# A change to a kernel

A Trainium2 kernel in Tile. Each change is traced through the code before it is run; then its result is given, and at the end why.

## The inputs

From the reference program:

~~~python
D_MODEL = 1024
BATCH = 1
SEQ = 256
DEPTH = 2
DEC_BATCH = 8
DEC_SEQ = 1
PAST_LEN = 256
PAGE_SIZE = 128
BRANCH_WIDTH = D_MODEL // 2
N_BRANCH = 3
GLA_HEADS = 4
GLA_DV = BRANCH_WIDTH // GLA_HEADS
GLA_DK = GLA_DV // 2
GLA_GATE_RANK = 16
GLA_GATE_NORMALIZER = 16.0
GLA_CHUNK = 64
GLA_NORM_EPS = 1e-5
MOBA_HEAD_DIM = 64
MOBA_HEADS = BRANCH_WIDTH // MOBA_HEAD_DIM
MOBA_BLOCK = 256
MOBA_TOPK = 3
MOBA_QBLOCK = 128
ROPE_THETA = 10000.0
RWKV_HEAD = 64
RWKV_HEADS = BRANCH_WIDTH // RWKV_HEAD
RWKV_DECAY_RANK = 64
RWKV_A_RANK = 64
RWKV_GATE_RANK = 128
RWKV_DECAY_SCALE = 0.606531
RWKV_GN_EPS = 64e-5
RWKV_PROJ = 3 * BRANCH_WIDTH + RWKV_DECAY_RANK + RWKV_A_RANK + RWKV_GATE_RANK
GLA_COLS = (GLA_HEADS * GLA_DK, GLA_HEADS * GLA_DK, BRANCH_WIDTH, GLA_GATE_RANK, BRANCH_WIDTH)
MOBA_COLS = (BRANCH_WIDTH, BRANCH_WIDTH, BRANCH_WIDTH)
IN_SPLITS = GLA_COLS + MOBA_COLS + (RWKV_PROJ, N_BRANCH * D_MODEL)
IN_PROJ = sum(IN_SPLITS)
D_FF = 4 * D_MODEL
~~~

The reference program's inputs, by name, type and shape:

~~~text
x_prompt: float32 [1, 256, 1024]
x_sample: float32 [8, 1, 1024]
cache_k: float32 [2, 20, 128, 8, 64]
cache_v: float32 [2, 20, 128, 8, 64]
page_table: int32 [8, 2]
state_gla: float32 [2, 8, 4, 64, 128]
state_wkv: float32 [2, 8, 8, 64, 64]
state_shift: float32 [2, 8, 1792]
w_in: float32 [2, 1024, 7952]
b_gate: float32 [2, 3, 1024]
gla_gk_up: float32 [2, 16, 256]
gla_gk_bias: float32 [2, 256]
gla_norm_w: float32 [2, 128]
rwkv_mu: float32 [2, 1792]
rwkv_w0: float32 [2, 512]
rwkv_w_up: float32 [2, 64, 512]
rwkv_a0: float32 [2, 512]
rwkv_a_up: float32 [2, 64, 512]
rwkv_g_up: float32 [2, 128, 512]
rwkv_k_k: float32 [2, 512]
rwkv_k_a: float32 [2, 512]
rwkv_r_k: float32 [2, 8, 64]
rwkv_ln_w: float32 [2, 512]
rwkv_ln_b: float32 [2, 512]
w_branch: float32 [2, 3, 512, 1024]
w_out: float32 [2, 1024, 1024]
ln1_g: float32 [2, 1024]
ln1_b: float32 [2, 1024]
w_up: float32 [2, 1024, 4096]
w_down: float32 [2, 4096, 1024]
ln2_g: float32 [2, 1024]
ln2_b: float32 [2, 1024]
~~~

## The kernel

This version passes the check below. Parts that the changes do not touch are left out, as marked.

~~~python
import math
from contextlib import ExitStack
import numpy as np
import concourse.bass as bass
import concourse.tile as tile
from concourse import mybir
from concourse._compat import with_exitstack
F32 = mybir.dt.float32
F32R = mybir.dt.float32r
I32 = mybir.dt.int32
# ... lines 11 to 16 stand in the diff
NS = 8
N = T + NS
# ... lines 19 to 21 left out
KT = D // 128
PAGE = 128
# ... lines 24 to 34 stand in the diff
               ("b_gate", 24), ("gk_bias", 2), ("gnw", 1), ("ln1_g", 8), ("ln1_b", 8), ("ln2_g", 8), ("ln2_b", 8)):
    PRM[_n] = _o
    _o += _w
NPRM = _o
# ... lines 39 to 45 stand in the diff
def host_consts():
    c = np.zeros((128, NCST), np.float32)
    def put(name, a):
        o, w = CST[name]
        c[:, o:o + w] = a
# ... lines 51 to 74 left out
    put("sin", np.sin(ang.astype(np.float64)))
    sc = np.ones(N)
    sc[0:T:64] = 0.0
    sc[T:] = 0.0
# ... lines 79 to 84 stand in the diff
    nc = tc.nc
    V, A, G, PE, SP = nc.vector, nc.scalar, nc.gpsimd, nc.tensor, nc.sync
    cpool = ctx.enter_context(tc.tile_pool(name="cpool", bufs=1))
# ... lines 88 to 94 stand in the diff
    t2 = ctx.enter_context(tc.tile_pool(name="t2", bufs=NT2))
    pmm = ctx.enter_context(tc.tile_pool(name="pmm", bufs=2, space=PSUM))
    pbk = ctx.enter_context(tc.tile_pool(name="pbk", bufs=6, space=PSUM))
    alpha = (2 * depth) ** 0.25
    HALF = [slice(0, 64), slice(64, 128)]
    def T1(shape, name):
# ... lines 101 to 106 stand in the diff
        PE.matmul(out, l, r, start=start, stop=stop)
    def split(src, hi, lo):
        A.copy(hi, src)
        V.tensor_sub(lo, src, hi.bitcast(F32))
    class Weights:
        def __init__(self):
            self.loaded = self.cut = self.used = 0
            self.st, self.pc = {}, {}
            self.total = depth * NCHUNK
# ... lines 116 to 118 left out
                t = wst.tile([128, 8, 128], F32, tag="st", name="st")
# ... lines 120 to 129 left out
                    wh = wsp.tile([128, 4, 128], F32R, tag="wh", name="wh")
# ... lines 131 to 143 left out
    class Bg:
        def __init__(self):
# ... lines 146 to 155 stand in the diff
    bg = Bg()
    def part(ps, w, base, rh, rl, k0, nk, first=True, last=True):
# ... lines 158 to 195 stand in the diff
    for n_, e_ in enumerate((1e-5, 1e-12, 64e-5)):
        V.memset(eps[:, n_:n_ + 1], e_)
    pt_i = cpool.tile([128, 16], I32, name="pt_i")
    G.dma_start(pt_i, i["page_table"].partition_broadcast(128))
    iot = cpool.tile([128, 1], I32, name="iot")
    G.iota(iot, pattern=[[0, 1]], base=0, channel_multiplier=1)
    idx = []
    def make_idx():
# ... lines 204 to 208 left out
        for l in range(depth):
# ... lines 210 to 212 left out
                V.tensor_scalar(f, f, float(l * rows), None, op0=OP.add)
            t = cpool.tile([128, 16], I32, name=f"idx{l}")
# ... lines 215 to 302 stand in the diff
        wa = lpool.tile([128, W], F32, tag="wa", name="wa")
        gku = lpool.tile([16, 256], F32, tag="gku", name="gku")
        glow_w = lpool.tile([128, KT, 16], F32, tag="glw", name="glow_w")
        glow_h = lpool.tile([128, KT, 16], F32R, tag="glh", name="glow_h")
        glow_l = lpool.tile([128, KT, 16], F32R, tag="gll", name="glow_l")
# ... lines 308 to 313 left out
        SP.dma_start(gku, i["gku"][l])
        SP.dma_start(glow_w, i["glow"][l])
        V.tensor_scalar(half[:, 0:8], P("w0", 0, 8), 0.5, None, op0=OP.mult)
        V.tensor_scalar(half[:, 8:32], P("b_gate", 0, 24), 0.5, None, op0=OP.mult)
# ... lines 318 to 329 stand in the diff
                    PE.transpose(ps[:, m], src[:, m, T:N], ident)
                return ps
            prp, pst = [None] * 4, [None] * 4
            sho = sm.tile([128, 14, 9], F32, tag="sho", name="sho")
# ... lines 334 to 342 left out
                    V.scalar_tensor_tensor(d[:, j], d[:, j], P("mu", 4 * g + j), pr[:, j, 1:N + 1], op0=OP.mult, op1=OP.add)
                G.tensor_copy(sho[:, 4 * g:4 * g + n, :], pr[:, :, T:N + 1])
            def rwkv():
# ... lines 346 to 369 left out
                    V.tensor_tensor_scan(Gc[:, m], C("scan"), sg[:, m], 0.0, op0=OP.mult, op1=OP.add)
# ... lines 371 to 376 left out
                wS = sm.tile([128, 4, NS], F32, tag="wS", name="wS")
# ... lines 378 to 387 left out
                kx = pst[1]
                yield
                k7 = slot([128, 4, N], "k7")
                sqs = []
                for m in range(4):
                    V.tensor_scalar(k7[:, m], a7[:, m], P("k_a", m), ka1[:, m:m + 1], op0=OP.mult, op1=OP.add)
                    sq = T1([128, N], "sq")
# ... lines 395 to 417 stand in the diff
                while pst[0] is None:
                    yield
                r7 = pst[0]
# ... lines 421 to 448 left out
                V.tensor_scalar(Dg, Mt[:, :, :, 0:16], C("rm", 0, 1), None, op0=OP.mult)
                for k in range(1, 4):
                    V.scalar_tensor_tensor(Dg, Mt[:, :, :, 16 * k:16 * k + 16], C("rm", k, k + 1), Dg, op0=OP.mult, op1=OP.add)
# ... lines 452 to 464 left out
                v7 = pst[2]
                yield
                for m in range(4):
                    ps = bank([128, N], "bo")
                    mm(ps, C("bones"), rks[m])
# ... lines 470 to 493 stand in the diff
                for j in range(15):
                    tmp = T1([128, 15 - j, j + 1], "tmp")
                    V.tensor_tensor(tmp, Mb[:, j + 1:16, j:j + 1].to_broadcast([128, 15 - j, j + 1]),
                                    Tb[:, 0, j:j + 1, 0:j + 1].to_broadcast([128, 15 - j, j + 1]), op=OP.mult)
# ... lines 498 to 502 left out
                SP.dma_start(td.rearrange("b q z i j -> (b q) (z i j)"), Tb.rearrange("q z i j -> q (z i j)"))
                TZ = T2([128, 2, 16, 16], "TZ")
                for b in range(8):
# ... lines 506 to 540 stand in the diff
                    for z, t in ((0, Tt), (1, Zt)):
                        (V.tensor_scalar if z else G.tensor_scalar)(
                            t[:, :, :, 16 * k:16 * k + 16], TZ[:, z].rearrange("r (c p) j -> r c p j", c=4), C("rm", k, k + 1), None, op0=OP.mult)
# ... lines 544 to 659 left out
                ds = []
                for m in range(4):
                    ps = bank([128, N], "gm")
                    mm(ps, C("bones"), ys[:, m])
                    d = T1([128, N], "gd")
                    V.scalar_tensor_tensor(d, ps, -1.0 / 64, ys[:, m], op0=OP.mult, op1=OP.add)
                    sq = T1([128, N], "sq")
# ... lines 667 to 685 stand in the diff
                    V.tensor_tensor(ys[:, m], d, ps, op=OP.mult)
# ... lines 687 to 691 left out
            for m in order:
                g = m // 4
# ... lines 694 to 724 stand in the diff
            def gla():
                zb = T2([128, 2, N], "zb")
                az = T2([128, 2, N], "az")
# ... lines 728 to 738 left out
                    V.tensor_tensor_scan(Gg[:, m], C("scan"), zb[:, m], 0.0, op0=OP.mult, op1=OP.add)
# ... lines 740 to 814 left out
                os_ = gv
# ... lines 816 to 828 left out
                for hp in range(2):
                    for q in range(2):
                        bs = slice(4 * q, 4 * q + 4)
                        S0 = T2([128, 4, 128], "gS0")
# ... lines 833 to 843 left out
                        pso = bank([128, 4, 2], "gos")
# ... lines 845 to 847 left out
                sqs = []
                for h in range(4):
                    sq = T1([128, N], "sq")
# ... lines 851 to 867 stand in the diff
            gla_ready = []
            gla_gen = gla()
# ... lines 870 to 881 stand in the diff
                    ps = bank([128, N], "rot")
                    mm(ps, C("rot"), t[:, m])
                    u = T1([128, N], "rsn")
                    V.tensor_tensor(u, ps, C("sin"), op=OP.mult)
                    G.tensor_tensor(t[:, m], t[:, m], C("cos"), op=OP.mult)
# ... lines 887 to 897 stand in the diff
                while "mk" not in moba_ready:
# ... lines 899 to 902 left out
                om = mq
                qx = [T2([128, 16, 32], f"qx{e}") for e in range(2)]
# ... lines 905 to 908 left out
                for h2 in range(2):
                    f = HALF[h2]
                    for e in range(2):
                        bs = slice(T + 4 * e, T + 4 * e + 4)
                        for m in range(4):
# ... lines 914 to 920 stand in the diff
                SP.dma_start(o["v"][l], mv)
                vtm = [T2([128, 512], "vtm") for _ in range(2)]
# ... lines 923 to 931 left out
                pss = bank([128, 2], "ssn")
                for e in range(2):
                    mm(pss[:, e:e + 1], qk[:, e].rearrange("p c j -> p (c j)"), ones[:, 0:1])
# ... lines 935 to 949 stand in the diff
                    V.copy_predicated(sc[:, e, 0:256], gs[:, e, 0:1].bitcast(I32).to_broadcast([128, 256]), pss)
                V.tensor_reduce(gs[:, :, 1], sc, axis=AX.X, op=OP.max)
# ... lines 952 to 964 left out
                spt = T2([128, 2, 2, 128], "spt")
                A.copy(spt, ps)
                pow_ = bank([128, 2, 4, 32], "pow")
                mm(pow_, ones, dg)
                for h2 in range(2):
                    f = HALF[h2]
# ... lines 971 to 989 stand in the diff
                        ps = bank([128, 3, 128], "pT")
                        for q in range(3):
                            PE.transpose(ps[:, q], ex[h2][:, q * 128:(q + 1) * 128], ident)
# ... lines 993 to 1003 left out
                for m in range(4):
                    ex = []
                    for h2 in range(2):
# ... lines 1007 to 1012 left out
                        e_ = T2([128, 384], "e_")
# ... lines 1014 to 1030 left out
            bg.add(moba_gen)
            proj(mk, 4)
# ... lines 1033 to 1057 stand in the diff
                            w = weights.next()
# ... lines 1059 to 1102 stand in the diff
    out = {}
    x = np.concatenate([v["x_prompt"].reshape(T, D), v["x_sample"].reshape(NS, D)], 0)
    out["xt"] = f(x.T.reshape(KT, 128, N).transpose(1, 0, 2))
# ... lines 1106 to 1148 left out
def kernel(**inputs):
# ... lines 1150 to 1156 left out
    for n, a in lay.items():
        arrays[f"in_{n}"] = a
        ins[n] = nc.dram_tensor(f"in_{n}", a.shape, mybir.dt.from_np(a.dtype), kind="ExternalInput").ap()
# ... lines 1160 to 1166 stand in the diff
    f = np.ascontiguousarray
    y = r["y"].transpose(2, 1, 0).reshape(N, D)
# ... lines 1169 to 1178 left out
~~~

## The check

Each version is built for the chip and then run in the instruction-level simulator with its race detector on. The run must end, and the outputs must be finite and agree with the reference within bounds. A version can fail by a data race, a semaphore race, a deadlock, NaN or inf, wrong values, a read of memory that it has not written, or a refusal by the build. The simulator fills memory that was never written with NaN and refuses most reads of bytes that still belong to an earlier tile. Tile gives a tile its slot at its first write; tiles of one tag take their slots in the order in which the code first writes them, while other ready work may be reordered; a deadlock over slots is found when the kernel is built.

## Change 1, to the kernel above

~~~diff
--- before.py
+++ after.py
@@ -11,6 +11,7 @@
 AF = mybir.ActivationFunctionType
 OP = mybir.AluOpType
 AX = mybir.AxisListType
+ALL = slice(None)
 PSUM = bass.MemoryType.PSUM
 D = 1024
 T = 256
@@ -24,11 +25,12 @@
 KAPPA = 0.606531
 SPLITS = (256, 256, 512, 16, 512, 512, 512, 512, PROJ, 3 * D)
 NCHUNK = 146
-NS4 = 12
+NBIG = 22
 NT1 = 15
 NT2 = 19
 NST = 3
-NWP = 4
+NWP = 6
+ND = 7
 PRM = {}
 _o = 0
 for _n, _w in (("mu", 14), ("w0", 4), ("a0", 4), ("k_k", 4), ("k_a", 4), ("r_k", 4), ("ln_w", 4), ("ln_b", 4),
@@ -39,7 +41,7 @@
 CST = {}
 _o = 0
 for _n, _w in (("ident", 128), ("rot", 128), ("bones", 128), ("mn", 128), ("low", 64), ("lev", 64), ("gla", 128), ("causal", 128), ("db", 8), ("cos", N), ("sin", N),
-               ("scan", N), ("i16", 256), ("rm", 4)):
+               ("scan", N), ("i16", 256), ("rm", 4), ("d8", 8), ("sel4", 4), ("selv", 64), ("ph", 8), ("b32", 32), ("e32", 128), ("e1", 128)):
     CST[_n] = (_o, _w)
     _o += _w
 NCST = _o
@@ -79,6 +81,14 @@
     put("i16", np.eye(16).reshape(1, 256))
     put("rm", (p64[:, None] // 16 == np.arange(4)[None, :]))
     put("scan", sc[None, :])
+    put("d8", p[:, None] % 8 == np.arange(8)[None, :])
+    put("sel4", p[:, None] // 32 == np.arange(4)[None, :])
+    c32 = np.arange(32)[None, :]
+    put("b32", c32 // 16 == p[:, None] // 64)
+    put("e32", (p[:, None] % 16 == 0) & (p[:, None] % 32 // 16 == p[None, :] // 64))
+    put("e1", (p[:, None] % 32 == 0) & (p[None, :] >= 0))
+    put("selv", np.concatenate([c32 == 16 + p[:, None], c32 == 24 + p[:, None]], 1) * (p[:, None] < 8))
+    put("ph", (p[:, None] // 32 * 2 + p[:, None] % 16 // 8 == np.arange(8)[None, :]) & (p[:, None] % 32 < 16))
     return c
 @with_exitstack
 def kernel_body(ctx: ExitStack, tc: tile.TileContext, i, o, depth):
@@ -88,7 +98,7 @@
     lpool = ctx.enter_context(tc.tile_pool(name="lpool", bufs=1))
     wst = ctx.enter_context(tc.tile_pool(name="wst", bufs=NST))
     wsp = ctx.enter_context(tc.tile_pool(name="wsp", bufs=NWP))
-    xp = ctx.enter_context(tc.tile_pool(name="xp", bufs=1))
+    big = ctx.enter_context(tc.tile_pool(name="big", bufs=NBIG))
     dr = ctx.enter_context(tc.tile_pool(name="dr", bufs=1, space=bass.MemoryType.DRAM))
     sm = ctx.enter_context(tc.tile_pool(name="sm", bufs=1))
     t1 = ctx.enter_context(tc.tile_pool(name="t1", bufs=NT1))
@@ -101,6 +111,15 @@
         return t1.tile(shape, F32, tag="t", name=name)
     def T2(shape, name):
         return t2.tile(shape, F32, tag="t", name=name)
+    def slot(shape, name, dt=F32):
+        return big.tile(shape, dt, tag="s", name=name)
+    class Rows:
+        def __init__(self, n, name, dt=F32, width=N):
+            self.t = [slot([128, 4, width], name, dt) for _ in range(n // 4)]
+        def __getitem__(self, at):
+            return self.t[at[1] // 4][at[0], at[1] % 4]
+        def f32(self, k):
+            return self.t[k // 4][:, k % 4].bitcast(F32)
     def bank(shape, name):
         return pbk.tile(shape, F32, tag="bk", name=name)
     def mm(out, l, r, start=True, stop=True):
@@ -146,10 +165,16 @@
             self.gens = []
         def add(self, g):
             self.gens.append(g)
+        def run(self, g):
+            if g is not None:
+                self.gens.insert(0, g)
         def step(self):
             for g in list(self.gens):
                 if next(g, "end") == "end":
                     self.gens.remove(g)
+        def drain(self):
+            while self.gens:
+                self.step()
         def finish(self, g):
             while g in self.gens:
                 self.step()
@@ -158,38 +183,62 @@
         for k in range(nk):
             wh, wl = w[(base + k) // 4]
             a, b = wh[:, (base + k) % 4], wl[:, (base + k) % 4]
-            mm(ps, a, rh[:, k0 + k], first and k == 0, False)
-            mm(ps, a, rl[:, k0 + k], False, False)
-            mm(ps, b, rh[:, k0 + k], False, last and k == nk - 1)
-    def unit(emit, rh, rl):
+            mm(ps, a, rh[ALL, k0 + k], first and k == 0, False)
+            mm(ps, a, rl[ALL, k0 + k], False, False)
+            mm(ps, b, rh[ALL, k0 + k], False, last and k == nk - 1)
+    def unit(emit, x):
         w = weights.next()
-        ps = pmm.tile([128, N], F32, tag="mm", name="ps")
+        rh, rl = x.operand()
+        norm = x.norm if x.early else None
+        if norm:
+            ps = bank([128, N + 2], "ps")
+        else:
+            ps = pmm.tile([128, N], F32, tag="mm", name="ps")
         part(ps, w, 0, rh, rl, 0, 4, True, False)
         bg.step()
         part(ps, w, 4, rh, rl, 4, 4, False, True)
-        emit(ps)
+        if norm:
+            x.early -= 1
+            wgb = sm.tile([128, 2], F32, tag="wgb", name="wgb", bufs=4)
+            A.copy(wgb, ps[:, N:N + 2])
+            bg.add(norm.fix(ps, wgb[:, 0:1], lambda u: emit(u, wgb[:, 1:2])))
+        else:
+            bg.run(emit(ps, None))
         bg.step()
+    def evac(dst, ps, bias):
+        if bias is None:
+            A.copy(dst, ps)
+        else:
+            A.activation(dst, ps, AF.Identity, bias=bias)
+    class Trunk:
+        def __init__(self, h, l, norm=None, early=0):
+            self.h, self.l, self.norm, self.early = h, l, norm, early
+        def operand(self):
+            if self.early:
+                return self.norm.ch, self.norm.cl
+            if self.norm is not None and self.h is None:
+                bg.finish(self.norm.gen)
+                self.h, self.l = self.norm.xh, self.norm.xl
+            return self.h, self.l
     cst = cpool.tile([128, NCST], F32, name="cst")
     def C(name, lo=0, hi=None, p0=0, p1=128):
         b, w = CST[name]
         return cst[p0:p1, b + lo:b + (w if hi is None else hi)]
     ident = C("ident")
-    x0 = xp.tile([128, KT, N], F32, tag="acc", name="x0")
-    xh = xp.tile([128, KT, N], F32R, tag="xh", name="xh")
-    xl = xp.tile([128, KT, N], F32R, tag="xl", name="xl")
+    x0, xh, xl = Rows(KT, "x0"), Rows(KT, "xh", F32R), Rows(KT, "xl", F32R)
     for e in range(4):
-        SP.dma_start(x0[:, 2 * e:2 * e + 2], i["xt"][:, 2 * e:2 * e + 2])
+        SP.dma_start(x0.t[e // 2][:, 2 * (e % 2):2 * (e % 2) + 2], i["xt"][:, 2 * e:2 * e + 2])
         if e == 0:
             weights.load_to(1)
     for k in range(KT):
-        split(x0[:, k], xh[:, k], xl[:, k])
+        split(x0[ALL, k], xh[ALL, k], xl[ALL, k])
         if k == 1:
             weights.cut_to(0)
     SP.dma_start(cst, i["consts"])
+    ones7 = cpool.tile([128, 128], F32, name="ones7")
+    V.memset(ones7, 1.0 / 128)
     onesd = cpool.tile([128, 128], F32, name="onesd")
     V.memset(onesd, 1.0 / D)
-    ones5 = cpool.tile([128, 128], F32, name="ones5")
-    V.memset(ones5, 2.0 / D)
     ones = cpool.tile([128, 128], F32, name="ones")
     V.memset(ones, 1.0)
     eps = cpool.tile([128, 3], F32, name="eps")
@@ -215,88 +264,111 @@
             V.tensor_copy(t, f)
             idx.append(t)
     class LayerNorm:
-        def __init__(self, xh, xl):
-            self.xh, self.xl = xh.bitcast(F32), xl.bitcast(F32)
-            self.s = xp.tile([128, KT, N], F32, tag="acc", name="s")
+        def __init__(self, P, gname, bname, x, mode):
+            self.P, self.gn, self.bn, self.x, self.mode = P, gname, bname, x, mode
+            self.s = Rows(KT, "s")
             self.k = None
+            if mode != "last":
+                self.ch, self.cl = Rows(KT, "ch", F32R, N + 2), Rows(KT, "cl", F32R, N + 2)
+                for e in range(2):
+                    h, lo = self.ch.t[e], self.cl.t[e]
+                    g, b = P(gname, 4 * e, 4), P(bname, 4 * e, 4)
+                    A.mul(h[:, :, N], g, -1.0)
+                    A.copy(h[:, :, N + 1], b)
+                    V.scalar_tensor_tensor(lo[:, :, N], g, -1.0, h[:, :, N].bitcast(F32), op0=OP.mult, op1=OP.subtract)
+                    V.tensor_sub(lo[:, :, N + 1], b, h[:, :, N + 1].bitcast(F32))
         def prepare(self, m):
-            s = self.s[:, m]
-            A.mul(s, self.xh[:, m], alpha)
-            V.scalar_tensor_tensor(s, self.xl[:, m], alpha, s, op0=OP.mult, op1=OP.add)
+            s = self.s[ALL, m]
+            if isinstance(self.x, Rows):
+                A.mul(s, self.x[ALL, m], alpha)
+            else:
+                A.mul(s, self.x.h.f32(m), alpha)
+                V.scalar_tensor_tensor(s, self.x.l.f32(m), alpha, s, op0=OP.mult, op1=OP.add)
             if self.k is not None:
                 G.tensor_tensor(s, s, self.k, op=OP.subtract)
             self.prepared = m + 1
-        def square_sum(self, m, eng):
+        def add(self, m, ps):
+            s = self.s[ALL, m]
+            V.tensor_tensor(s, s, ps, op=OP.add)
+            if m == 0:
+                bg.add(self.shift())
+            else:
+                self.take(m)
+        def take(self, m):
+            s = self.s[ALL, m]
+            if self.mode != "last":
+                h, lo = self.ch[ALL, m][:, 0:N], self.cl[ALL, m][:, 0:N]
+                A.mul(h, s, self.P(self.gn, m))
+                V.scalar_tensor_tensor(lo, s, self.P(self.gn, m), h.bitcast(F32), op0=OP.mult, op1=OP.subtract)
             sq = T1([128, N], "sq")
-            A.activation(sq, self.s[:, m], AF.Square)
+            A.activation(sq, s, AF.Square)
             if m == 0:
+                self.a1 = T1([128, N], "a1")
+                G.tensor_copy(self.a1, s)
                 self.a2 = sq
             else:
-                eng.tensor_tensor(self.a2, self.a2, sq, op=OP.add)
-        def add(self, m, ps):
-            s = self.s[:, m]
-            V.tensor_tensor(s, s, ps, op=OP.add)
-            if m < 4:
-                if m == 0:
-                    self.a1 = T1([128, N], "a1")
-                    G.tensor_copy(self.a1, s)
-                else:
-                    G.tensor_tensor(self.a1, self.a1, s, op=OP.add)
-                if m == 3:
-                    bg.add(self.shift())
-            else:
                 e = V if m == KT - 1 else G
+                e.tensor_tensor(self.a2, self.a2, sq, op=OP.add)
                 e.tensor_tensor(self.a1, self.a1, s, op=OP.add)
-                self.square_sum(m, e)
         def shift(self):
             yield
             pk = bank([128, N], "pk")
-            mm(pk, ones5, self.a1)
+            mm(pk, ones7, self.s[ALL, 0])
             self.k = T1([128, N], "kb")
             A.copy(self.k, pk)
-            self.a1 = T1([128, N], "a1")
             for q in range(self.prepared):
-                s = self.s[:, q]
+                s = self.s[ALL, q]
                 G.tensor_tensor(s, s, self.k, op=OP.subtract)
-                if q > 3:
-                    continue
-                if q == 0:
-                    G.tensor_copy(self.a1, s)
-                else:
-                    G.tensor_tensor(self.a1, self.a1, s, op=OP.add)
-                self.square_sum(q, G)
-        def finish(self, P, gname, bname, more):
+            self.take(0)
+        def fix(self, ps, wg, emit):
+            u = T1([128, N], "u")
+            V.scalar_tensor_tensor(u, self.mu, wg, ps[:, 0:N], op0=OP.mult, op1=OP.add)
+            yield
+            G.tensor_tensor(u, u, self.rs, op=OP.mult)
+            yield
+            yield from emit(u) or ()
+        def finish(self):
+            self.gen = self.normalise()
+            bg.add(self.gen)
+            if self.mode == "last":
+                bg.finish(self.gen)
+        def normalise(self):
             p1 = bank([128, N], "lnm")
             mm(p1, onesd, self.a1)
             p2 = bank([128, N], "lnv")
             mm(p2, onesd, self.a2)
+            mu = self.mu = T1([128, N], "mu")
+            A.copy(mu, p1)
             d2 = T1([128, N], "d2")
             A.activation(d2, p1, AF.Square)
             V.scalar_tensor_tensor(d2, p2, 1e-5, d2, op0=OP.add, op1=OP.subtract)
-            rs = T1([128, N], "rs")
+            rs = self.rs = T1([128, N], "rs")
             A.activation(rs, d2, AF.Sqrt)
             V.reciprocal(rs, rs)
-            nd = T1([128, N], "nd")
-            V.scalar_tensor_tensor(nd, p1, -1.0, rs, op0=OP.mult, op1=OP.mult)
-            if more:
-                xh = xp.tile([128, KT, N], F32R, tag="xh", name="xh")
-                xl = xp.tile([128, KT, N], F32R, tag="xl", name="xl")
-            else:
-                xh = xl = None
+            yield
+            if self.mode == "keep":
+                for _ in range(16):
+                    yield
+            if self.mode == "split":
+                self.xh, self.xl = Rows(KT, "xh", F32R), Rows(KT, "xl", F32R)
             for k in range(KT):
-                s = self.s[:, k]
-                V.tensor_tensor(s, s, rs, op=OP.mult)
-                (G if k % 2 else V).tensor_tensor(s, s, nd, op=OP.add)
-                A.activation(s, s, AF.Identity, scale=P(gname, k), bias=P(bname, k))
-                if more:
-                    split(s, xh[:, k], xl[:, k])
-                else:
+                s = self.s[ALL, k]
+                (G if self.mode == "keep" else V).tensor_tensor(s, s, mu, op=OP.subtract)
+                if self.mode == "keep":
+                    yield
+                    yield
+                (G if self.mode == "keep" or k % 2 else V).tensor_tensor(s, s, rs, op=OP.mult)
+                A.activation(s, s, AF.Identity, scale=self.P(self.gn, k), bias=self.P(self.bn, k))
+                if self.mode == "split":
+                    split(s, self.xh[ALL, k], self.xl[ALL, k])
+                elif self.mode == "last":
                     SP.dma_start(o["y"][:, k], s)
-            return xh, xl
+                yield
+    x = Trunk(xh, xl)
     for l in range(depth):
-        prm = lpool.tile([128, NPRM], F32, tag="prm", name="prm")
+        prm = lpool.tile([128, NPRM], F32, tag="prm", name="prm", bufs=2)
         SP.dma_start(prm, i["prm"][l])
-        def P(name, j=0, n=1):
+        def P(name, j=0, n=1, prm=prm):
             b = PRM[name] + j
             return prm[:, b:b + n]
         gup = lpool.tile([128, W], F32, tag="gup", name="gup")
@@ -318,12 +390,20 @@
         V.tensor_scalar(ka1, P("k_a", 0, 4), -1.0, 1.0, op0=OP.mult, op1=OP.add)
         if l == 0:
             make_idx()
-        with ExitStack() as mix:
-            yp = mix.enter_context(tc.tile_pool(name=f"yp_{l}", bufs=1))
-            pp = mix.enter_context(tc.tile_pool(name=f"pp_{l}", bufs=1))
-            s4 = mix.enter_context(tc.tile_pool(name=f"s4_{l}", bufs=NS4))
-            def slot(shape, name):
-                return s4.tile(shape, F32, tag="s", name=name)
+        if True:
+            def row_norm(sqs, sel, scale, e_):
+                lhs = ones[:, 0:32] if sel == "ones" else C(sel)
+                ps = bank([128, N], "rn")
+                for m in range(4):
+                    mm(ps[32 * m:32 * m + 32], lhs, sqs[m])
+                rs = T1([128, N], "rn")
+                A.activation(rs, ps, AF.Sqrt, bias=eps[:, e_:e_ + 1], scale=scale)
+                V.reciprocal(rs, rs)
+                return rs
+            def spread(rs, sel, m):
+                ps = bank([128, N], "sp")
+                mm(ps, C(sel, p0=32 * m, p1=32 * m + 32), rs[32 * m:32 * m + 32])
+                return ps
             def tok_rows(src, n, name):
                 ps = bank([NS, n, 128], name)
                 for m in range(n):
@@ -395,23 +475,13 @@
                     A.activation(sq, kx[:, m], AF.Square, scale=P("k_k", m))
                     sqs.append(sq)
                 yield
-                rin = slot([128, 4, N], "rin")
-                pss = []
-                for m in range(4):
-                    ps = bank([128, N], "n2")
-                    mm(ps, C("bones"), sqs[m])
-                    pss.append(ps)
-                for m in range(4):
-                    A.activation(rin[:, m], pss[m], AF.Sqrt, bias=eps[:, 1:2])
-                yield
                 G.tensor_tensor(k7, k7, kx, op=OP.mult)
-                V.reciprocal(rin[:, 0:2], rin[:, 0:2])
-                yield
-                V.reciprocal(rin[:, 2:4], rin[:, 2:4])
+                rin = row_norm(sqs, "b32", 1.0, 1)
                 yield
                 kk = slot([128, 4, N], "kk")
                 for m in range(4):
-                    V.scalar_tensor_tensor(kk[:, m], kx[:, m], P("k_k", m), rin[:, m], op0=OP.mult, op1=OP.mult)
+                    ps = spread(rin, "e32", m)
+                    V.scalar_tensor_tensor(kk[:, m], kx[:, m], P("k_k", m), ps, op0=OP.mult, op1=OP.mult)
                 yield
                 b7 = slot([128, 4, N], "b7")
                 V.tensor_tensor(b7, kk, a7, op=OP.mult)
@@ -470,24 +540,28 @@
                     V.tensor_tensor(bon[:, m], ps, v7[:, m], op=OP.mult)
                 yield
                 ysm = sm.tile([128, 4, NS], F32, tag="ysm", name="ysm")
-                Lk = T2([128, 4, 128], "Lk")
-                G.memset(Lk, 0.0)
-                Vr = T1([128, 4, 64], "Vr")
-                G.memset(Vr, 0.0)
-                kb = sm.tile([128, 4, 40], F32, tag="kb", name="kb")
+                KB = sm.tile([128, 4, 4, NS], F32, tag="KB", name="KB")
+                G.memset(KB, 0.0)
+                kb = sm.tile([128, 4, 4, NS], F32, tag="kb", name="kb")
                 G.memset(kb, 0.0)
-                rb = sm.tile([128, 4, NS, 2], F32, tag="rb", name="rb")
+                rb = sm.tile([128, 4, 4, NS], F32, tag="rb", name="rb")
                 G.memset(rb, 0.0)
-                bT = tok_rows(b7, 4, "bT")
-                kT = tok_rows(k7, 4, "kT")
-                vT = tok_rows(v7, 4, "vT")
                 for h2 in range(2):
                     f = HALF[h2]
-                    A.mul(Lk[32 * h2:32 * h2 + NS, :, f], bT[:, :, f], -1.0)
-                    V.tensor_copy(Lk[64 + 32 * h2:64 + 32 * h2 + NS, :, f], kT[:, :, f])
-                    A.copy(Vr[64 + 32 * h2:64 + 32 * h2 + NS], vT[:, :, f])
-                    G.tensor_copy(kb[f, :, 32 * h2:32 * h2 + NS], kk[f, :, T:N])
-                    G.tensor_copy(rb[f, :, :, h2], r7[f, :, T:N])
+                    G.tensor_scalar(KB[f, :, h2], b7[f, :, T:N], -1.0, None, op0=OP.mult)
+                    G.tensor_copy(KB[f, :, 2 + h2], k7[f, :, T:N])
+                    G.tensor_copy(kb[f, :, h2], kk[f, :, T:N])
+                    G.tensor_copy(rb[f, :, h2], r7[f, :, T:N])
+                vT = tok_rows(v7, 4, "vT")
+                Vr = T2([NS, 4, 128], "Vr")
+                A.copy(Vr, vT)
+                def four(t):
+                    return t.rearrange("f p g b -> f p (g b)")
+                ps = bank([128, 128], "Lk")
+                for p in range(4):
+                    mm(ps[32 * p:32 * p + 32], four(KB)[:, p], ident)
+                Lk = T1([128, 128], "Lk")
+                V.tensor_copy(Lk, ps)
                 Tb = T2([128, 2, 16, 16], "Tb")
                 G.tensor_copy(Tb[:, 0], C("i16").rearrange("q (i j) -> q i j", i=16))
                 yield
@@ -506,35 +580,46 @@
                     for z in range(2):
                         SP.dma_start(TZ[16 * b:16 * b + 16, z], td[b, :, z].rearrange("q i j -> i q j"))
                 yield
+                S0 = []
                 for hf in range(2):
-                    S0 = slot([128, 2, NS, 64], "S0")
-                    SP.dma_start(S0, i["wkv0"][l, :, 2 * hf:2 * hf + 2])
-                    Rr = slot([128, 2, NS, 64], "Rr")
-                    G.memset(Rr[32:64], 0.0)
-                    yield
-                    for e in range(2):
-                        p = 2 * hf + e
-                        ps = bank([40, NS, 64], "sa")
-                        mm(ps, kb[:, p], S0[:, e])
-                        V.tensor_tensor(Rr[0:40, e], ps, C("db", p1=40)[:, :, None].to_broadcast([40, NS, 64]), op=OP.mult)
-                        G.tensor_tensor(Rr[64:104, e], Vr[64:104, p, None, :].to_broadcast([40, NS, 64]),
-                                        C("db", p0=64, p1=104)[:, :, None].to_broadcast([40, NS, 64]), op=OP.mult)
-                        G.tensor_tensor(S0[:, e], S0[:, e], wS[:, p, :, None].to_broadcast([128, NS, 64]), op=OP.mult)
-                    yield
-                    for e in range(2):
-                        ps = bank([128, NS, 64], "op")
-                        mm(ps, Lk[0:104, 2 * hf + e], Rr[0:104, e])
-                        V.tensor_tensor(S0[:, e], S0[:, e], ps, op=OP.add)
-                    yield
-                    SP.dma_start(o["wkvs"][l, :, 2 * hf:2 * hf + 2], S0)
-                    ps = bank([128, 2, 4, 4], "ysp")
-                    for e in range(2):
-                        for q in range(4):
-                            mm(ps[:, e, q], S0[:, e, 2 * q:2 * q + 2], rb[:, 2 * hf + e, 2 * q:2 * q + 2])
-                    for bl in range(2):
-                        for h2 in range(2):
-                            V.tensor_copy(ysm[HALF[h2], 2 * hf:2 * hf + 2, bl:NS:2], ps[HALF[bl], :, :, 2 * bl + h2])
-                    yield
+                    t = slot([128, 2, NS, 64], "S0")
+                    SP.dma_start(t, i["wkv0"][l, :, 2 * hf:2 * hf + 2])
+                    S0.append(t)
+                ps = bank([128, NS, 64], "sa")
+                for p in range(4):
+                    mm(ps[32 * p:32 * p + 32], four(kb)[:, p], S0[p // 2][:, p % 2], True, False)
+                for h2 in range(2):
+                    for p in range(4):
+                        mm(ps[32 * p:32 * p + 32], C("selv", 32 * h2, 32 * h2 + 32, p1=NS),
+                           Vr[:, p, None, HALF[h2]].to_broadcast([NS, NS, 64]), False, h2 == 1)
+                Rr = T2([128, NS, 64], "Rr")
+                V.tensor_tensor(Rr, ps, C("d8")[:, :, None].to_broadcast([128, NS, 64]), op=OP.mult)
+                for p in range(4):
+                    t = S0[p // 2][:, p % 2]
+                    G.tensor_tensor(t, t, wS[:, p, :, None].to_broadcast([128, NS, 64]), op=OP.mult)
+                yield
+                for p in range(4):
+                    t = S0[p // 2][:, p % 2]
+                    ps = bank([128, NS, 64], "op")
+                    mm(ps, Lk[32 * p:32 * p + 32], Rr[32 * p:32 * p + 32])
+                    V.tensor_tensor(t, t, ps, op=OP.add)
+                    if p % 2:
+                        yield
+                ps = bank([128, NS, 64], "ysr")
+                for p in range(4):
+                    mm(ps[32 * p:32 * p + 32], four(rb)[:, p], S0[p // 2][:, p % 2])
+                for hf in range(2):
+                    SP.dma_start(o["wkvs"][l, :, 2 * hf:2 * hf + 2], S0[hf])
+                Yr = T2([128, NS, 64], "Yr")
+                V.tensor_tensor(Yr, ps, C("d8")[:, :, None].to_broadcast([128, NS, 64]), op=OP.mult)
+                yield
+                ps = bank([128, 4, 4, 2], "ysp")
+                for q in range(4):
+                    mm(ps[:, q], Yr[:, 2 * q:2 * q + 2], C("ph"))
+                for bl in range(2):
+                    for h2 in range(2):
+                        V.tensor_copy(ysm[HALF[h2], :, bl:NS:2], ps[HALF[bl], :, :, h2].rearrange("f q p -> f p q"))
+                yield
                 Zt = slot([128, 4, 4, 64], "Zt")
                 Tt = slot([128, 4, 4, 64], "Tt")
                 for k in range(4):
@@ -667,19 +752,11 @@
                     A.activation(sq, d, AF.Square)
                     ds.append((d, sq))
                 yield
-                pss = []
+                rs = row_norm([t[1] for t in ds], "b32", 1.0 / 64, 2)
+                yield
                 for m in range(4):
-                    ps = bank([128, N], "gv")
-                    mm(ps, C("bones"), ds[m][1])
-                    pss.append(ps)
-                for m in range(4):
-                    rs = ds[m][1]
-                    A.activation(rs, pss[m], AF.Sqrt, bias=eps[:, 2:3], scale=1.0 / 64)
-                yield
-                for m in range(4):
-                    d, rs = ds[m]
-                    V.reciprocal(rs, rs)
-                    V.scalar_tensor_tensor(d, d, P("ln_w", m), rs, op0=OP.mult, op1=OP.mult)
+                    d = ds[m][0]
+                    V.scalar_tensor_tensor(d, d, P("ln_w", m), spread(rs, "e32", m), op0=OP.mult, op1=OP.mult)
                     V.scalar_tensor_tensor(d, d, P("ln_b", m), bon[:, m], op0=OP.add, op1=OP.add)
                     ps = bank([128, N], "zg")
                     mm(ps, gup[:, m * 128:(m + 1) * 128], sgr)
@@ -694,31 +771,31 @@
                 if m in (12, 0, 4, 8):
                     prp[g] = slot([128, 2 if m == 12 else 4, N + 1], "prp")
                     G.memset(prp[g][:, :, 0:1], 0.0)
-                def emit(ps):
-                    A.copy(prp[g][:, m % 4, 1:N + 1], ps)
+                def emit(ps, bias, m=m, g=g):
+                    evac(prp[g][:, m % 4, 1:N + 1], ps, bias)
                     if m % 4 == 3 or m == 13:
                         tok_shift(g)
-                unit(emit, xh, xl)
+                unit(emit, x)
             SP.dma_start(o["shift"][l], sho)
             gq = T2([128, 2, N], "gq")
             gk = T2([128, 2, N], "gk")
-            gv = pp.tile([128, 4, N], F32, tag="gv", name="gv")
-            go = pp.tile([128, 4, N], F32, tag="go", name="go")
-            mq = pp.tile([128, 4, N], F32, tag="mq", name="mq")
-            mk = pp.tile([128, 4, N], F32, tag="mk", name="mk")
-            mv = pp.tile([128, 4, N], F32, tag="mv", name="mv")
+            gv = slot([128, 4, N], "gv")
+            go = slot([128, 4, N], "go")
+            mq = slot([128, 4, N], "mq")
+            mk = slot([128, 4, N], "mk")
+            mv = slot([128, 4, N], "mv")
             def proj(dst, n):
                 for j in range(n):
-                    unit(lambda ps: A.copy(dst[:, j], ps), xh, xl)
+                    unit(lambda ps, bias: evac(dst[:, j], ps, bias), x)
             proj(gq, 2)
             proj(gk, 2)
             A.copy(glow_h, glow_w)
             V.tensor_sub(glow_l, glow_w, glow_h.bitcast(F32))
             ps = pmm.tile([128, N], F32, tag="mm", name="psg")
             for k in range(KT):
-                mm(ps[0:16], glow_h[:, k], xh[:, k], k == 0, False)
-                mm(ps[0:16], glow_h[:, k], xl[:, k], False, False)
-                mm(ps[0:16], glow_l[:, k], xh[:, k], False, k == KT - 1)
+                mm(ps[0:16], glow_h[:, k], x.h[ALL, k], k == 0, False)
+                mm(ps[0:16], glow_h[:, k], x.l[ALL, k], False, False)
+                mm(ps[0:16], glow_l[:, k], x.h[ALL, k], False, k == KT - 1)
             glow = T1([16, N], "glow")
             A.copy(glow, ps[0:16])
             bg.step()
@@ -851,17 +928,10 @@
                     A.activation(sq, os_[:, h], AF.Square)
                     sqs.append(sq)
                 yield
-                pss = []
+                rs = row_norm(sqs, "ones", 1.0 / 128, 0)
+                yield
                 for h in range(4):
-                    ps = bank([128, N], "grm")
-                    mm(ps, ones, sqs[h])
-                    pss.append(ps)
-                for h in range(4):
-                    A.activation(sqs[h], pss[h], AF.Sqrt, bias=eps[:, 0:1], scale=1.0 / 128)
-                yield
-                for h in range(4):
-                    V.reciprocal(sqs[h], sqs[h])
-                    V.scalar_tensor_tensor(sqs[h], os_[:, h], P("gnw"), sqs[h], op0=OP.mult, op1=OP.mult)
+                    V.scalar_tensor_tensor(sqs[h], os_[:, h], P("gnw"), spread(rs, "e1", h), op0=OP.mult, op1=OP.mult)
                     V.tensor_tensor(os_[:, h], sqs[h], go[:, h], op=OP.mult)
                     if h % 2:
                         yield
@@ -870,12 +940,12 @@
             bg.add(gla_gen)
             proj(gv, 4)
             for j in range(4):
-                def emit_go(ps):
+                def emit_go(ps, bias):
                     s = T1([128, N], "sig")
                     A.activation(s, ps, AF.Tanh, scale=0.5)
                     V.tensor_scalar(s, s, 0.5, 0.5, op0=OP.mult, op1=OP.add)
                     V.tensor_tensor(go[:, j], s, ps, op=OP.mult)
-                unit(emit_go, xh, xl)
+                unit(emit_go, x)
             gla_ready.append(1)
             def rope(t):
                 for m in range(4):
@@ -887,11 +957,15 @@
                     G.tensor_tensor(t[:, m], t[:, m], u, op=OP.add)
                     if m % 2:
                         yield
-            def gather(src, b, g):
-                t = T2([128, 512], src)
-                G.indirect_dma_start(out=t, out_offset=None, in_=i[src],
-                                     in_offset=bass.IndirectOffsetOnAxis(ap=idx[l][:, 2 * b + g:2 * b + g + 1], axis=0))
-                return t
+            def gather4(src, n):
+                out = []
+                for c in range(4):
+                    t = T2([128, 512], src)
+                    k = 2 * (4 * (n // 2) + c) + n % 2
+                    G.indirect_dma_start(out=t, out_offset=None, in_=i[src],
+                                         in_offset=bass.IndirectOffsetOnAxis(ap=idx[l][:, k:k + 1], axis=0))
+                    out.append(t)
+                return out
             def moba():
                 yield
                 yield from rope(mq)
@@ -914,7 +988,7 @@
                             G.tensor_copy(qx[e][f, m:16:4, 2 * m + h2], mq[f, m, bs])
                         G.tensor_tensor(qk[f, e, :, h2:8:2], mq[f, :, bs].rearrange("p m b -> p b m"),
                                         mk[f, :, bs].rearrange("p m b -> p b m"), op=OP.mult)
-                kc = [gather("kcache", 0, g) for g in range(2)]
+                kc = gather4("kcache", 0)
                 while "mv" not in moba_ready:
                     yield
                 yield
@@ -935,15 +1009,12 @@
                 V.tensor_copy(sc[:, :, 256], pss)
                 for e in range(2):
                     pss = bank([128, 256], "ss")
-                    for c in range(4):
-                        b = 4 * e + c
-                        for g in range(2):
-                            for m in range(4):
-                                mm(pss[32 * c:32 * c + 32, g * 128:(g + 1) * 128], qx[e][:, 4 * c + m], kc[g][:, m * 128:(m + 1) * 128], m == 0, m == 3)
-                        if b + 1 < NS:
-                            kc = [gather("kcache", b + 1, g) for g in range(2)]
-                        else:
-                            vc = [gather("vcache", 0, g) for g in range(2)]
+                    for g in range(2):
+                        for m in range(4):
+                            for c in range(4):
+                                mm(pss[32 * c:32 * c + 32, g * 128:(g + 1) * 128], qx[e][:, 4 * c + m], kc[c][:, m * 128:(m + 1) * 128], m == 0, m == 3)
+                        n = 2 * e + g + 1
+                        kc = gather4("vcache" if n == 4 else "kcache", n % 4)
                         yield
                     V.tensor_reduce(gs[:, e, 0:1], pss, axis=AX.X, op=OP.add)
                     V.tensor_scalar(gs[:, e, 0:1], gs[:, e, 0:1], 0.0, 0.0, op0=OP.mult, op1=OP.is_equal)
@@ -971,19 +1042,22 @@
                     V.tensor_tensor(om[f, :, T:N].rearrange("p m b -> p b m"), pow_[f].rearrange("p e c j -> p (e c) j")[:, :, h2:8:2],
                                     mv[f, :, T:N].rearrange("p m b -> p b m"), op=OP.mult)
                 yield
-                pso = bank([128, NS, 4, 2], "so")
-                for b in range(NS):
+                vc = kc
+                pso = bank([128, 2, 4, 4], "so")
+                for e in range(2):
+                    pov = bank([128, NS, 64], "pov")
+                    for g in range(2):
+                        for c in range(4):
+                            mm(pov[32 * c:32 * c + 32], spt[:, e, g, 32 * c:32 * c + 32], vc[c], g == 0, g == 1)
+                        if e + g < 2:
+                            vc = gather4("vcache", 2 * e + g + 1)
+                        yield
+                    ov = T2([128, NS, 64], "ov")
+                    V.tensor_tensor(ov, pov, C("db")[:, :, None].to_broadcast([128, NS, 64]), op=OP.mult)
                     for m in range(4):
-                        for g in range(2):
-                            w_ = 32 * (b % 4) + 2 * m
-                            mm(pso[:, b, m], vc[g][:, m * 128:(m + 1) * 128], spt[:, b // 4, g, w_:w_ + 2], g == 0, g == 1)
-                    if b + 1 < NS:
-                        vc = [gather("vcache", b + 1, g) for g in range(2)]
-                    yield
-                for h2 in range(2):
-                    f = HALF[h2]
-                    dst = om[f, :, T:N].rearrange("p m b -> p b m")
-                    V.tensor_tensor(dst, dst, pso[f, :, :, h2], op=OP.add)
+                        mm(pso[:, e, m], ov[:, 2 * m:2 * m + 2], C("sel4"))
+                dst = om[:, :, T:N].rearrange("p m (e c) -> p e m c", e=2)
+                V.tensor_tensor(dst, dst, pso, op=OP.add)
                 def pv(m, ex):
                     po = bank([128, T], "po")
                     for h2 in range(2):
@@ -1033,25 +1107,25 @@
             moba_ready.append("mk")
             proj(mv, 4)
             moba_ready.append("mv")
-            acc = xp.tile([128, KT, N], F32, tag="acc", name="acc")
+            acc = Rows(KT, "acc")
             for n_, gen in ((0, gla_gen), (1, moba_gen), (2, rwkv_gen)):
                 yh = None
                 for q in range(2):
                     gts = []
                     for j in range(4):
                         m = 4 * q + j
-                        def emit(ps):
+                        def emit(ps, bias):
                             gt = T1([128, N], "gt")
                             A.activation(gt, ps, AF.Tanh, bias=half[:, 8 + n_ * 8 + m:9 + n_ * 8 + m], scale=0.5)
                             gts.append(gt)
-                        unit(emit, xh, xl)
+                        unit(emit, x)
                     if yh is None:
                         bg.finish(gen)
                         yf = (gv, mq, y_rwkv[0])[n_]
-                        yh = yp.tile([128, 4, N], F32R, tag="yh", name="yh")
-                        yl = yp.tile([128, 4, N], F32R, tag="yl", name="yl")
+                        yh = Rows(4, "yh", F32R)
+                        yl = Rows(4, "yl", F32R)
                         for m in range(4):
-                            split(yf[:, m], yh[:, m], yl[:, m])
+                            split(yf[:, m], yh[ALL, m], yl[ALL, m])
                     for e in range(4):
                         m = 4 * q + e
                         if e % 2 == 0:
@@ -1059,44 +1133,48 @@
                         ps = pmm.tile([128, N], F32, tag="mm", name="psb")
                         part(ps, w, 4 * (e % 2), yh, yl, 0, 4)
                         if n_ == 0:
-                            V.scalar_tensor_tensor(acc[:, m], gts[e], 1.0, ps, op0=OP.add, op1=OP.mult)
+                            V.scalar_tensor_tensor(acc[ALL, m], gts[e], 1.0, ps, op0=OP.add, op1=OP.mult)
                         else:
                             V.scalar_tensor_tensor(gts[e], gts[e], 1.0, ps, op0=OP.add, op1=OP.mult)
-                            G.tensor_tensor(acc[:, m], acc[:, m], gts[e], op=OP.add)
+                            G.tensor_tensor(acc[ALL, m], acc[ALL, m], gts[e], op=OP.add)
                         bg.step()
-        with ExitStack() as wo:
-            mp = wo.enter_context(tc.tile_pool(name=f"mp_{l}", bufs=1))
-            mh = mp.tile([128, KT, N], F32R, name="mh")
-            ml = mp.tile([128, KT, N], F32R, name="ml")
+        if True:
+            mh, ml = Rows(KT, "mh", F32R), Rows(KT, "ml", F32R)
             for k in range(KT):
-                A.mul(mh[:, k], acc[:, k], 0.5)
-                V.scalar_tensor_tensor(ml[:, k], acc[:, k], 0.5, mh[:, k].bitcast(F32), op0=OP.mult, op1=OP.subtract)
-            ln = LayerNorm(xh, xl)
+                A.mul(mh[ALL, k], acc[ALL, k], 0.5)
+                V.scalar_tensor_tensor(ml[ALL, k], acc[ALL, k], 0.5, mh.f32(k), op0=OP.mult, op1=OP.subtract)
+            ln = LayerNorm(P, "ln1_g", "ln1_b", x, "keep")
             for m in range(KT):
                 ln.prepare(m)
-                unit(lambda ps: ln.add(m, ps), mh, ml)
-            xh, xl = ln.finish(P, "ln1_g", "ln1_b", True)
-        with ExitStack() as mlp:
-            hp_ = mlp.enter_context(tc.tile_pool(name=f"h_{l}", bufs=1))
-            hh = hp_.tile([128, 32, N], F32R, name="hh")
-            hl = hp_.tile([128, 32, N], F32R, name="hl")
+                unit(lambda ps, bias: ln.add(m, ps), Trunk(mh, ml))
+            ln.finish()
+            x = Trunk(None, None, ln, 32)
+            hh, hl = [], []
             for m in range(32):
-                def emit_h(ps):
+                if m % 4 == 0:
+                    hh.append(Rows(4, "hh", F32R))
+                    hl.append(Rows(4, "hl", F32R))
+                def emit_h(ps, bias, h=hh[m // 4][ALL, m % 4], lo=hl[m // 4][ALL, m % 4]):
                     r = T1([128, N], "hr")
-                    A.activation(r, ps, AF.Relu)
-                    V.tensor_tensor(r, r, r, op=OP.mult)
-                    split(r, hh[:, m], hl[:, m])
-                unit(emit_h, xh, xl)
-            ln = LayerNorm(xh, xl)
+                    A.activation(r, ps, AF.Relu, bias=bias)
+                    yield
+                    G.tensor_tensor(r, r, r, op=OP.mult)
+                    yield
+                    split(r, h, lo)
+                unit(emit_h, x)
+            bg.drain()
+            ln = LayerNorm(P, "ln2_g", "ln2_b", ln.s, "split" if l + 1 < depth else "last")
             for m in range(KT):
                 ps = pmm.tile([128, N], F32, tag="mm", name="psd")
                 ln.prepare(m)
                 for q in range(4):
                     w = weights.next()
-                    part(ps, w, 0, hh, hl, 8 * q, 8, q == 0, q == 3)
+                    part(ps, w, 0, hh[2 * q], hl[2 * q], 0, 4, q == 0, False)
+                    part(ps, w, 4, hh[2 * q + 1], hl[2 * q + 1], 0, 4, False, q == 3)
                     bg.step()
                 ln.add(m, ps)
-            xh, xl = ln.finish(P, "ln2_g", "ln2_b", l + 1 < depth)
+            ln.finish()
+            x = Trunk(None, None, ln, ND)
 def _layout(v):
     L = v["w_in"].shape[0]
     f = np.ascontiguousarray
@@ -1160,7 +1238,7 @@
     for n, s in (("y", (128, KT, N)), ("k", (L, 128, 4, N)), ("v", (L, 128, 4, N)), ("glap", (L, 128, 2, 128)),
                  ("glas", (L, 128, 2, NS, 128)), ("wkvp", (L, 128, 4, 64)), ("wkvs", (L, 128, 4, NS, 64)), ("shift", (L, 128, 14, 9))):
         outs[n] = nc.dram_tensor(f"out_{n}", s, F32, kind="ExternalOutput").ap()
-    with tile.TileContext(nc) as tc:
+    with tile.TileContext(nc, schedule_with_timeline_sim=True) as tc:
         kernel_body(tc, ins, outs, L)
     res = _run(nc, [arrays], core_ids=[0]).results[0]
     r = {n: np.asarray(res[f"out_{n}"]) for n in outs}
~~~

### Trace

1. Hunks in order.
- Constants: `ALL`, `NBIG = 22`, `NWP` 4→6, `ND = 7`; seven new `cst` columns (`d8`, `sel4`, `selv`, `ph`, `b32`, `e32`, `e1`).
- Pools `xp`, `yp`, `pp`, `s4`, `mp`, `h_` merge into `big` (tag `s`); new `slot`, `Rows`, `Bg.run`, `Bg.drain`.
- `unit` gains an early path: `bank([128, N+2])`, `wgb`, `norm.fix`. New `evac`, `Trunk`.
- `LayerNorm` is rewritten: `ch`/`cl` of width N+2, `mu`, `rs`, generator `normalise`.
- `prm` gets `bufs=2`; new `row_norm`, `spread`, used in three norms.
- RWKV sample path: `KB`, `kb`, `rb`, `Lk`, `Rr`, `Yr`, banks `sa`, `op`, `ysr`, `ysp`.
- Projections: `emit(ps, bias)`; `gv`..`mv` move to `big`.
- MoBA: `gather4`, `pss` loop reordered, `pov`, `ov`, `pso`.
- Tail: `acc`, `mh`, `hh` as `Rows`; `schedule_with_timeline_sim=True`.

2. SBUF. N = 264. The largest `big` tile is `[128,4,266]` fp32, 4256 bytes; 22 slots give about 91.4 KiB. `t2` holds `[128,2,264]`, 2112 × 19 = 40,128. `t1` gives 1056 × 15 = 15,840. `wst` gives 3 × 4096 = 12,288. `wsp`, with `wh` and `wl`, gives 2 × 6 × 2048 = 24,576. NCST = 776 + 792 + 260 + 372 = 2200 columns, 8800 bytes. The three ones tiles take 1536. Sum: 93,632 + 40,128 + 15,840 + 12,288 + 24,576 + 8,800 + 1,536 = 196,800, against about 212,992. That leaves about 16,190. Printed `lpool` tiles: `gup`, `wa` 2048 each if W = 512, `gku` 1024, `glow_*` 1536, `prm` 2 × 404 (101 columns): 7,464. `sm`: `sho` 504, `KB`/`kb`/`rb` 1536, `wS`, `ysm` 256, `wgb` small: about 2,400. About 6,300 bytes remain; further `sm` and `lpool` lines are left out.

3. `big` slots in the MLP. At the end of the `hh` loop: `ln.s` 2, `ch`/`cl` 4, `hh`/`hl` 16 = 22. `mh`/`ml` are last read in the out-projection; `x.h`/`x.l` in `prepare`. It fits exactly. The next LayerNorm writes `ch`, `cl` (4) and `s` (2): the old `ch`/`cl` free after unit 31, giving 4 slots. In layer 0 the constructor writes `ch.t[0]`, `cl.t[0]`, `ch.t[1]`, `cl.t[1]`, taking all four. Then `prepare(0)` runs `A.mul(s, self.x[ALL, m], alpha)` and first writes `s.t[0]`. Live then: old `ln.s` 2, `hh`/`hl` 16, new `ch`/`cl` 4 = 22. `s.t[0]` would be the 23rd.

4. Can any of the 22 be released without `s.t[0]`?
- Old `ln.s.t[0]` is read by `prepare(0..3)`, whose output is the new `s.t[0]`. It cannot go first.
- Old `ln.s.t[1]` is read by `prepare(4..7)`, which writes `s.t[1]`, first written after `s.t[0]` in tag order.
- New `ch`/`cl` are read in the next layer's early units and written by `take`, which needs `s`.
- `hh[j]`, `hl[j]` are last read by the matmuls of m = 7. These write `psd`, from `pmm` with `bufs=2`. The tile of m = 0 is released by `ln.add(0, ps)`: `V.tensor_tensor(s, s, ps)`, which needs `s.t[0]`. Likewise m = 1. So m = 2 gets no PSUM slot, m = 7 never runs, and `hh`/`hl` stay live.

5. Recount of the 22. `Rows(4, "hh")` makes `4 // 4` = 1 tile; the loop appends at m = 0, 4, …, 28: 8 `hh` and 8 `hl`, 16. `Rows(KT)` makes 2 tiles. The ln1 `s` is passed as `x` (`ln.s`), 2 tiles. Mode is `"split"` for l = 0 with depth 2, so `mode != "last"` creates `ch`, `cl`: 4 tiles, each written in `__init__` at columns N and N+1, before `prepare(0)` in code order. 16 + 2 + 4 = 22 = `NBIG`. New `s` needs 2 more, a peak of 24. For l = 1, mode `"last"` needs at most 16 + 2 + 2 = 20, which fits. The cycle in layer 0: `s.t[0]` waits for a slot, slots wait for `psd` m = 7, `psd` waits for `ln.add(0)`, which waits for `s.t[0]`. No schedule avoids it, since tiles of tag `s` take slots in written order.

6. Earlier points in build order. Operand legality: `spread` at m = 3 uses `C(sel, p0=96, p1=128)` and `rs[96:128]`; the Trainium skill, "TensorE: Matmul & The Clock Gate", allows tile positions 0/32/64/96 matching the start partitions. Each `spread` and each `op` takes its own `bank`, so the row tiles of these never share a bank while their tiles are live. `row_norm` writes four column tiles of one bank in different quadrants.

7. PSUM groups. `sa`: four starts in separate quadrants, then `selv` matmuls accumulate per quadrant; all operands start at partition 0. `pss`: for g = 1 the start at m = 0 clears bits in the quadrant, but the g = 0 group is finished and the Trainium skill, "PSUM — Partial Sum Buffer", says only bits are cleared, not data. `[128, NS, 64]` is 512 fp32, one bank; N+2 = 266 fits.

8. Values, briefly. `b32[p,c]` sums half `c//16`; `e32` picks rows 0 and 16 of each 32 for halves 0 and 1: consistent. Early path: `ps` = W·(g·s), column N = −W·g, column N+1 = W·b; `u = mu·wg + ps`, times `rs`, plus bias: the LayerNorm folded correctly. `ND = 7` early units cover only the `prp` emits, which take `bias`. `normalise` in `"split"` mode sets `xh` after one step and needs 9 steps.

9. Mixer phase demand on `big` depends on lines left out; a shortfall there could also be a slot deadlock. `fix` reads `self.mu`, set at the first step of `normalise`, which runs at the first `bg.step()` in unit 0, before `fix` is added.

10. Weighing. The slot count of steps 3 to 5 gives 23 tiles needed against 22 at ln2 of layer 0, with a closed cycle through `pmm`; it holds on every schedule and is found at build. The SBUF total appears to fit with a margin of some KiB, so a refusal for space ranks lower. Forecast: deadlock over `big` slots.

Verdict before the run: it deadlocks (chance of passing: 9 in 100).

### Result

The version deadlocked.

~~~text
DeadlockException: Deadlock detected!
Tile s_6645 (needed by I-6660, InstActivation from kernel.py::283) is waiting for a slot of tag 's' (without tag= or offset=, a tile's tag is its name) of pool 'big' (bufs=22); all of that tag's slots are held by ch_6647, ch_6648, cl_6649, cl_6650, hh_5153, hh_5338, hh_5520, hh_5709, hh_5899, hh_6088, hh_6272, hh_6454, hl_5154, hl_5339, hl_5521, hl_5710, hl_5900, hl_6089, hl_6273, hl_6455, s_4775, s_4776.
Tile psd_6955 (needed by I-6968, InstMatmult from kernel.py::126) is waiting for a slot of tag 'mm' of pool 'pmm' (bufs=2); all of that tag's slots are held by psd_6659, psd_6798.
Tile wh_6992 (needed by I-6994, InstTensorCopy from kernel.py::128) is waiting for a slot of tag 'wh' (without tag= or offset=, a tile's tag is its name) of pool 'wsp' (bufs=6); all of that tag's slots are held by wh_6880, wh_6884, wh_6914, wh_6918, wh_6958, wh_6962.
Tile st_7000 (needed by I-7001, InstDMACopy from kernel.py::139) is waiting for a slot of tag 'st' (without tag= or offset=, a tile's tag is its name) of pool 'wst' (bufs=3); all of that tag's slots are held by st_6888, st_6922, st_6966.
If the tiles on a line above must be live at the same time, raise bufs= for their tag or give some of them another tag.
  line 1241, in kernel: with tile.TileContext(nc, schedule_with_timeline_sim=True) as tc:
~~~

## Trying a fix

Steps 3 to 5 found this fault. In the message, `s_6645` waits behind 22 holders: 16 `hh`/`hl`, four new `ch`/`cl`, and `s_4775`, `s_4776` of ln1; `psd_6659` and `psd_6798` close the cycle. Rescaling ln1's `s` in place removes the extra allocation.

~~~diff
--- before.py
+++ after.py
@@ -267,5 +267,5 @@
         def __init__(self, P, gname, bname, x, mode):
             self.P, self.gn, self.bn, self.x, self.mode = P, gname, bname, x, mode
-            self.s = Rows(KT, "s")
+            self.s = x if isinstance(x, Rows) else Rows(KT, "s")
             self.k = None
             if mode != "last":
~~~

ln2 now takes no new `s`: `prepare` scales each row in place after `bg.drain()`, and nothing reads the old row later. The peak is 16 + 4 + 2 = 22, equal to `NBIG`, so `ln.add(0, ps)` can run and free `psd`, at no cost in SBUF. The remaining risk is a fault the deadlock hid: slot demand in the second layer's mixer, where `ch`, `cl` and `s` overlap `xh` and `xl`. Chance of passing: 77 in 100.

The patched version passed the check.

The run confirms that, once `ln2` scales the rows of `ln1` in place, the build gets past this point and the check passes; the patched version was not run on a chip. The patch cures the fault for the check. It gives up a separate copy of the `ln1` result, which nothing reads again. `LayerNorm.__init__` held the one printed slip, so no other place needs mending. The forecast's doubts about the second layer's mixer and the SBUF total did not come true.

## Why change 1 failed

The rule comes from the check: a tile gets its slot at its first write, and tiles of one tag are first written in code order. So a wait for a slot is fatal when each holder can leave only after the waiting tile has been written.

Before the change `s` sat in `xp`, and `hh` and `hl` had a pool of their own, so they never competed for slots. The merge into `big` put them under one count. The change also made `prepare` of `ln2` read the `s` of `ln1`, where it had read `xh` and `xl`, so the two old `s` tiles stay live beside `hh` and `hl` until the new `s` is written. This is a true allocation cycle.

On a chip. The build stops while the instructions are being ordered, so no program exists and nothing reaches a chip.

The trace in hindsight. Steps 3 to 5 decided it, with the right cause. Two counts in the trace are false, and neither changes the verdict. Step 5's "a peak of 24" is one too many: the old `s.t[0]` is last read in `prepare(3)`, before `prepare(4)` first writes the new `s.t[1]`, so 23 slots are needed, as step 10 says. Step 2's 776 columns should be 904 (`ident` to `db`), so `NCST` is 2328, `cst` takes 9,312 bytes, and the margin is 512 bytes smaller.

Step 2 rested on left-out `sm` and `lpool` lines and on an assumed W = 512. Step 9 rested on left-out mixer lines. The patched version keeps the pools, the mixer and the operands of steps 6 to 8 unchanged, so its pass settles those doubts for the build and the simulator. The trace named no second fault, and the run showed none.

To carry over. When several pools are merged into one tag with a fixed `bufs`, count the tiles live at each first write in code order, constructor writes included. Where a step reads an old tile and writes a new one of the same tag, count both, and check whether any holder can be released without the new tile.
